# A change to a kernel

A Trainium2 kernel in raw Bass for eight cores. Each change is traced through the code before it is run; then its result is given, and at the end why.

## The inputs

From the reference program:

~~~python
D_MODEL = 1024
BATCH = 8
SEQ = 2048
DEPTH = 1
DEC_BATCH = 128
DEC_SEQ = 1
MIX_WIDTH = 2 * D_MODEL
CONV_CH = MIX_WIDTH // 2
CONV_GROUPS = 16
SHORT_CONV_W = 3
SSM_CH = MIX_WIDTH - CONV_CH
SSM_HEAD_DIM = 64
SSM_HEADS = SSM_CH // SSM_HEAD_DIM
SSM_GROUPS = 2
SSM_STATE = 128
SSM_CONV_W = 4
SSM_CHUNK = 128
XBC_CH = SSM_CH + 2 * SSM_GROUPS * SSM_STATE
IN_COLS = 3 * CONV_CH + SSM_CH + XBC_CH + SSM_HEADS
D_FF = 4 * D_MODEL
ALPHA = (2 * DEPTH) ** 0.25
BETA = (8 * DEPTH) ** -0.25
LN_EPS = 1e-5
RMS_EPS = 1e-5
def setup_inputs(seed: int = 0) -> dict:
    key = jax.random.key(seed)
    ks = jax.random.split(key, 32)
    f32 = jnp.float32
    nrm = lambda k, shape, s: jax.random.normal(k, shape, f32) * s
    dt0 = jnp.exp(jax.random.uniform(ks[20], (DEPTH, SSM_HEADS), f32, np.log(1e-3), np.log(1e-1)))
    return {
        'x_prompt': nrm(ks[0], (BATCH, SEQ, D_MODEL), 1.0),
        'x_sample': nrm(ks[1], (DEC_BATCH, DEC_SEQ, D_MODEL), 1.0),
        'state_conv': nrm(ks[2], (DEPTH, DEC_BATCH, SHORT_CONV_W - 1, CONV_CH), 1.0),
        'state_ssm_conv': nrm(ks[3], (DEPTH, DEC_BATCH, SSM_CONV_W - 1, XBC_CH), 1.0),
        'state_ssm': nrm(ks[4], (DEPTH, DEC_BATCH, SSM_HEADS, SSM_HEAD_DIM, SSM_STATE), 0.1),
        'c_prompt': nrm(ks[5], (BATCH, D_MODEL), 1.0),
        'c_sample': nrm(ks[6], (DEC_BATCH, D_MODEL), 1.0),
        'w_ada': nrm(ks[7], (DEPTH, D_MODEL, 6 * D_MODEL), 0.1 * D_MODEL ** -0.5),
        'b_ada': nrm(ks[8], (DEPTH, 6 * D_MODEL), 0.01),
        'w_in': nrm(ks[9], (DEPTH, D_MODEL, IN_COLS), D_MODEL ** -0.5),
        'conv_w': nrm(ks[10], (DEPTH, SHORT_CONV_W, CONV_CH), SHORT_CONV_W ** -0.5),
        'conv_norm_w': 1.0 + nrm(ks[11], (DEPTH, CONV_CH), 0.02),
        'ssm_conv_w': nrm(ks[12], (DEPTH, SSM_CONV_W, XBC_CH), SSM_CONV_W ** -0.5),
        'ssm_conv_b': nrm(ks[13], (DEPTH, XBC_CH), 0.01),
        'dt_bias': dt0 + jnp.log(-jnp.expm1(-dt0)),
        'a_log': jnp.log(jax.random.uniform(ks[14], (DEPTH, SSM_HEADS), f32, 1.0, 16.0)),
        'd_skip': 1.0 + nrm(ks[15], (DEPTH, SSM_HEADS), 0.02),
        'ssm_norm_w': 1.0 + nrm(ks[16], (DEPTH, SSM_CH), 0.02),
        'w_out': nrm(ks[17], (DEPTH, MIX_WIDTH, D_MODEL), BETA * MIX_WIDTH ** -0.5),
        'ln1_g': 1.0 + nrm(ks[18], (DEPTH, D_MODEL), 0.02),
        'ln1_b': nrm(ks[19], (DEPTH, D_MODEL), 0.01),
        'w_up': nrm(ks[21], (DEPTH, D_MODEL, D_FF), D_MODEL ** -0.5),
        'w_down': nrm(ks[22], (DEPTH, D_FF, D_MODEL), BETA * D_FF ** -0.5),
        'ln2_g': 1.0 + nrm(ks[23], (DEPTH, D_MODEL), 0.02),
        'ln2_b': nrm(ks[24], (DEPTH, D_MODEL), 0.01),
    }
~~~

## The kernel

This version passes the check below. Parts that the changes do not touch are left out, as marked.

~~~python
import numpy as np
from contextlib import ExitStack
import concourse.bass as bass
import concourse.mybir as mybir
from concourse.bass_utils import run_bass_kernel_spmd
F32 = mybir.dt.float32
BF16 = mybir.dt.bfloat16
AF = mybir.ActivationFunctionType
ALU = mybir.AluOpType
AX = mybir.AxisListType
T = 2048
NS = 16
NTOK = T + NS
ALPHA = 2.0 ** 0.25
LN_EPS = 1e-5 / (ALPHA * ALPHA)
RMS_EPS = 1e-5
NSLOT = 5
# ... lines 18 to 20 left out
V_BADA, V_CW, V_CNW, V_SCW, V_SCB = 0, 48, 72, 80, 128
V_L1G, V_L1B, V_L2G, V_L2B = 140, 148, 156, 164
V_DCH, V_ALCH, V_DTBCH, V_SNWCH = 172, 180, 188, 196
# ... lines 24 to 28 left out
def bc(ap, shape):
    return ap.broadcast_to(shape)
def mm(pe, out, pairs):
    last = None
    for i, (l, m) in enumerate(pairs):
        last = pe.matmul(out, lhsT=l, rhs=m, start=(i == 0), stop=(i == len(pairs) - 1))
    return last
def heads(ap):
    return ap.rearrange("p (h x) -> p h x", x=64)
def build_program():
    nc = bass.Bass("TRN2", target_bir_lowering=False)
    din = lambda n, sh: nc.dram_tensor(n, sh, F32, kind="ExternalInput").ap()
    dout = lambda n, sh: nc.dram_tensor(n, sh, F32, kind="ExternalOutput").ap()
    xT_d = din("xT", [4, 128, 4096])
    xsT_d = din("xsT", [128, 8 * NS])
    cT_d = din("cT", [128, 8 * 17])
# ... lines 45 to 50 stand in the diff
    cst_d = din("consts", [128, NC_])
    yT_d = dout("yT", [4, 128, 4096])
    ysT_d = dout("ysT", [128, 8 * NS])
# ... lines 54 to 56 left out
    ncs_d = dout("ncs", [128, 8 * NS * 2])
    nscs_d = dout("nscs", [128, 12 * NS * 3])
    nss_d = dout("nss", [NS, 128, 1024])
    bc_d = nc.dram_tensor("bc_rows", [NS, 512], F32, kind="Internal").ap()
    with ExitStack() as es:
        sem = lambda n: es.enter_context(nc.semaphore(n))
        sb = lambda n, sh, dt=F32: es.enter_context(nc.sbuf_tensor("s_" + n, sh, dt))
# ... lines 64 to 67 left out
        vecs = sb("vecs", [128, NV])
        cst = sb("cst", [128, NC_])
        mod = sb("mod", [128, 48, 17])
        cTf = sb("cTf", [128, 8, 17])
        cTb = sb("cTb", [128, 8, 17], BF16)
# ... lines 73 to 76 left out
        DI = sb("DI", [128, 8, 128], BF16)
# ... lines 78 to 82 left out
        wdt = sb("wdt", [128, 8, 16], BF16)
        A2 = sb("A2", [128, 8])
        B2 = sb("B2", [128, 8])
# ... lines 86 to 88 left out
        stsc = sb("stsc", [128, 12, NS, 3])
# ... lines 90 to 93 left out
        small = sb("small", [128, 64])
        psum = es.enter_context(nc.psum_tensor("pb", [128, 4096], F32))
        psumb = psum.bitcast(BF16)
        pb = [psum[:, i * 512:(i + 1) * 512] for i in range(8)]
# ... lines 98 to 103 left out
        r2f = lambda off, n: R2[:, off:off + n]
        r2b = lambda off, n: R2b[:, 2 * off:2 * off + n]
# ... lines 106 to 108 left out
        ones = cst[:, C_ONES:C_ONES + 128]
        blocks = []
        def addblk(d):
# ... lines 112 to 118 stand in the diff
                B_XBC.append(addblk(D_XBC + n))
            for _ in range(3 if n < 6 else 1):
                B_ADA.append(addblk(D_ADA + len(B_ADA)))
        B_Z = [addblk(D_Z + c) for c in range(4)]
        B_CONV = [[addblk(D_CONV + 3 * kb + g) for g in range(3)] for kb in range(4)]
        B_OUT = {}
        for cb, h in ((1, 1), (2, 0), (2, 1), (3, 0), (3, 1)):
            B_OUT[cb, h] = addblk(D_OUT + 2 * cb + h)
        B_UP, B_DN = [], []
        for q in range(4):
# ... lines 129 to 138 stand in the diff
        d_out = sem("d_out")
        d_wo = [sem(f"d_wo{i}") for i in range(3)]
        d_x = [sem(f"d_x{i}") for i in range(7)]
        c_act, c_dve = sem("c_act"), sem("c_dve")
        mm_ada, modv, u_act, u_dve, us_ok = sem("mm_ada"), sem("modv"), sem("u_act"), sem("u_dve"), sem("us_ok")
        mm_x, mm_xs, ac0, a_tail, tap, halo, silu, xsc, cs_ok, xcs_ok, l_ns, mm_dt, dts_ok = (
            sem(n) for n in ("mm_x", "mm_xs", "ac0", "a_tail", "tap", "halo", "silu", "xsc", "cs_ok", "xcs_ok", "l_ns", "mm_dt", "dts_ok"))
        p_dt, sp_dve, sp_act, p_cum, ac_act, ac_dve, v_a3, p_a3, a_a3 = (
            sem(n) for n in ("p_dt", "sp_dve", "sp_act", "p_cum", "ac_act", "ac_dve", "v_a3", "p_a3", "a_a3"))
        p_xT, p_bT, p_cb, p_row, p_seg, p_y, p_st, p_z, p_ss = (sem(n) for n in ("p_xT", "p_bT", "p_cb", "p_row", "p_seg", "p_y", "p_st", "p_z", "p_ss"))
        a_xt, a_btok, a_E, a_L, a_sbf, a_th, a_sq, a_rs = (sem(n) for n in ("a_xt", "a_btok", "a_E", "a_L", "a_sbf", "a_th", "a_sq", "a_rs"))
        v_xd, v_m, v_sadd, v_z, v_gate, v_fin, v_s0 = (sem(n) for n in ("v_xd", "v_m", "v_sadd", "v_z", "v_gate", "v_fin", "v_s0"))
        l_xw, l_ce, l_dec = sem("l_xw"), sem("l_ce"), sem("l_dec")
        sm_dve, sm_act, p_sT, a_bx, l_sd, v_st, p_zs, zs_ok, p_sn = (sem(n) for n in ("sm_dve", "sm_act", "p_sT", "a_bx", "l_sd", "v_st", "p_zs", "zs_ok", "p_sn"))
        p_g, p_h, p_b, p_q, a_gcs, a_cB, a_sqc, a_rsc, v_pf, v_cA, v_gb, v_ymc, v_cz, l_ncp, l_ncs = (
            sem(n) for n in ("p_g", "p_h", "p_b", "p_q", "a_gcs", "a_cB", "a_sqc", "a_rsc", "v_pf", "v_cA", "v_gb", "v_ymc", "v_cz", "l_ncp", "l_ncs"))
        mm_o, v_xs, v_dns = (sem(n) for n in ("mm_o", "v_xs", "v_dns"))
        LN = [dict((n, sem(f"{n}{j}")) for n in ("v_x", "a_lsq", "p_mean", "p_msq", "v_stat", "a_rstd", "v_ln", "l_ln", "a_ln", "v_sv")) for j in range(2)]
# ... lines 157 to 166 stand in the diff
        late_ada = lambda c: pb[7][:, 320 + (c - 16 - 6 * grp_of(c)) * 17:337 + (c - 16 - 6 * grp_of(c)) * 17]
        xdt = [R1[:, i * 1024:(i + 1) * 1024] for i in range(2)]
        xTb = R1[:, 2048:3072]
# ... lines 170 to 177 left out
        zs = [r2f(4096 + i * 2048, 2048).rearrange("p (k t) -> p k t", t=256) for i in range(2)]
        sel = r2b(8192, 2048)[0:48, :].rearrange("p (h s) -> p h s", s=128)
        nsel = r2b(9216, 2048)[0:48, :].rearrange("p (h s) -> p h s", s=128)
        Mh = [r2b(10240 + i * 1024, 2048).rearrange("p (h s) -> p h s", s=128) for i in range(2)]
        CE = [r2b(12288 + i * 1024, 2048).rearrange("p (h s) -> p h s", s=128) for i in range(2)]
# ... lines 183 to 206 left out
        Xt.append(R2[:, 16384:16512].rearrange("p (k t) -> p k t", t=NS))
        X1 = lambda kd, t0, n: Xt[t0 // 512][:, kd, t0 % 512:t0 % 512 + n]
        wo3 = [r2b(13312 + i * 1024, 2048).rearrange("p (k c) -> p k c", c=256) for i in range(3)]
# ... lines 210 to 217 left out
        ysTr = ysT_d.rearrange("p (k t) -> p k t", t=NS)
        iters = [(kb, cc, i) for kb in range(4) for cc in range(2) for i in range(5)]
        NI = len(iters)
        sample_at = lambda s: 2 * (s // 5) + (s % 5) // 2 if s < NI and s % 5 in (1, 3) else None
# ... lines 222 to 228 stand in the diff
        for n, b in enumerate(B_Z):
            used_up[b] = (p_zs, 1)
# ... lines 231 to 249 left out
        h_ready = [[q * 40 + 1 + max(g for g, (f, t) in enumerate(up_order(q)) if t == i) for i in range(5)] for q in range(4)]
        wout = lambda cb, h, kk, cc: (wo3[2 * cb + h] if 2 * cb + h < 3 else wslot(B_OUT[cb, h]))[:, kk, cc * 128:(cc + 1) * 128]
        loaded = lambda b: (d_w[b % NSLOT], 16 * (b // NSLOT + 1))
        wslot = lambda b: ring[b % NSLOT]
        col = lambda b, kk, cc: wslot(b)[:, kk, cc * 128:(cc + 1) * 128]
        def load_blocks(pool, b0, b1):
            for b in range(b0, b1):
                if b >= NSLOT:
                    pool.wait_ge(*used_up[b - NSLOT])
                pool.dma_start(out=wslot(b)[:, :, :], in_=blocks[b]).then_inc(d_w[b % NSLOT], 16)
        def pe_program(pe):
            def modulation(blk0, blk1):
                for c in range(2 * blk0, 2 * blk1):
# ... lines 263 to 274 stand in the diff
                if cc == 0 and h == 0:
                    pe.wait_ge(*loaded(b))
                if n >= 3:
                    pe.wait_ge(tap, 3 * (n - 2))
                    pe.wait_ge(a_tail, n - 2)
                for i in (2 * h, 2 * h + 1):
                    if kx == 0:
                        pe.wait_ge(u_act, 4 * (i + 1))
                        pe.wait_ge(u_dve, 4 * (i + 1))
                    last = mm(pe, xps[n % 3][:, (i % 2) * 512:(i % 2 + 1) * 512], [(col(b, kk, cc), Uv[:, kk, i * 512:(i + 1) * 512]) for kk in range(8)])
                last.then_inc(mm_x, 1)
                if n >= 8 and n % 4 == 1:
                    pe.wait_ge(modv, 2 + n // 4 - 1)
                if h == 1:
                    if kx == 0:
                        pe.wait_ge(us_ok, 2)
                    mm(pe, pb[7][:, kx * 16:(kx + 1) * 16], [(col(b, kk, cc), Uv[:, kk, T:NTOK]) for kk in range(8)]).then_inc(mm_xs, 1)
                if n == 4:
                    pe.wait_ge(d_wdt, 16)
# ... lines 294 to 300 stand in the diff
                    mm(pe, pb[6][:, 256:512], [(ones, dta)]).then_inc(p_cum, 1)
# ... lines 302 to 309 stand in the diff
                    for c in range(8):
                        last = pe.transpose(out=pbb[6][0:48, c * 128:(c + 1) * 128], in_=A3[:, q * 8 + c, :], identity=identb[:])
                    last.then_inc(p_a3, 1)
# ... lines 313 to 327 stand in the diff
                for j in range(4):
                    last = pe.matmul(pb[2][:, j * 128:(j + 1) * 128], lhsT=sel[:, 4 * q + j, :], rhs=acs3[:, c * 128:(c + 1) * 128], start=True, stop=True)
                last.then_inc(p_row, 1)
            def segs(c, q):
# ... lines 332 to 335 left out
                for j in range(4):
                    last = pe.matmul(pb[3][:, j * 128:(j + 1) * 128], lhsT=sel[:, 4 * q + j, :], rhs=acs3[:, c * 128:(c + 1) * 128], start=False, stop=(j == 3))
                last.then_inc(p_seg, 1)
            def gate_proj(c, u):
# ... lines 340 to 345 left out
                pe.wait_ge(*loaded(B_Z[ku]))
                for cc in range(2):
                    last = mm(pe, pb[7][:, cc * 256:(cc + 1) * 256], [(col(B_Z[ku], kk, cc), Uv[:, kk, (c // 2) * 256:(c // 2 + 1) * 256]) for kk in range(8)])
                last.then_inc(p_z, 1)
            def state(m, g):
# ... lines 351 to 353 left out
                mm(pe, pb[6][:, :], [(Btok[m % 2][:, g * 128:(g + 1) * 128], xdtw[m % 2][:, g * 512:(g + 1) * 512])]).then_inc(p_st, 1)
            def out_heads(m, g):
# ... lines 356 to 360 left out
                for kx in range(4 * g, 4 * g + 4):
                    cs = slice((kx % 4) * 128, (kx % 4 + 1) * 128)
                    pe.matmul(pb[4 + g][:, cs], lhsT=DI[:, kx, :], rhs=ymix[:, 8 + kx, m * 128:(m + 1) * 128], start=True, stop=False)
                    for h2 in range(2):
# ... lines 365 to 367 left out
                        last = pe.matmul(pb[4 + g][ps, cs], lhsT=Sbf[:, hs], rhs=CE[m % 2][:, h, :], start=False, stop=True)
                last.then_inc(p_y, 1)
            for c in range(18):
                m = c - 1
                if c < 16:
# ... lines 373 to 375 left out
                    for kx in range(8):
                        last = pe.transpose(out=pbb[0][:, kx * 128:(kx + 1) * 128], in_=ymix[:, 8 + kx, ts_], identity=identb[:])
                    last.then_inc(p_xT, 1)
                    if c >= 1:
                        pe.wait_ge(v_m, 4 * c)
# ... lines 381 to 386 stand in the diff
                        last = pe.matmul(pb[1][:, g * 128:(g + 1) * 128], lhsT=BCT[:, g, ts_], rhs=BCT[:, 2 + g, ts_], start=True, stop=True)
                    last.then_inc(p_cb, 1)
# ... lines 389 to 397 left out
                if c >= 3 and c % 2 == 1:
# ... lines 399 to 402 left out
                    for g in range(2):
                        last = mm(pe, pb[7][:, g * 256:(g + 1) * 256], [(onesb[:], sqp[:, 4 * g + kk, :]) for kk in range(4)])
                    last.then_inc(p_ss, 1)
# ... lines 406 to 409 left out
                if c == 16:
                    pe.wait_ge(v_z, 32)
                    for k in range(8):
                        last = mm(pe, pb[7][:, k * 16:(k + 1) * 16], [(col(B_Z[k // 2], kk, k % 2), Uv[:, kk, T:NTOK]) for kk in range(8)])
                    last.then_inc(p_zs, 1)
# ... lines 415 to 422 left out
            for k in range(4):
                last = pe.transpose(out=pb[0][0:16, k * 128:(k + 1) * 128], in_=xcs[:, 8 + k, :], identity=ident)
# ... lines 425 to 427 left out
            for s in range(NI + 2):
                if s < NI:
                    kb, cc, i = iters[s]
# ... lines 431 to 440 left out
                if 0 <= s - 1 < NI:
                    kb, cc, i = iters[s - 1]
# ... lines 443 to 464 left out
            for p, (t0, n) in enumerate(ORDER1):
                for kd in range(8):
                    cb, cc = divmod(kd, 2)
# ... lines 468 to 475 left out
                    if p == 0 and kd == 3:
                        pe.wait_ge(sm_act, 7)
                        for gr in range(2):
                            last = mm(pe, pb[7][:, gr * 16:(gr + 1) * 16], [(onesb[:], sqs[:, 4 * gr + kk, :]) for kk in range(4)])
# ... lines 480 to 486 left out
            for q in range(4):
                for j, (f, t) in enumerate(up_order(q)):
                    b, cc = B_UP[q][f // 2], f % 2
# ... lines 490 to 503 left out
                    mm(pe, bank_up(q, j)[:, 0:n], [(col(b, kk, cc), Vv[:, kk, t0:t0 + n]) for kk in range(8)]).then_inc(mm_up, 1)
                    if q == 0 and j == 1:
                        ln_stats(LN[0], 4, ORDER1)
                for j, (kd, t0, n) in enumerate(dn_order(q)):
                    b, cc = B_DN[q][kd // 2], kd % 2
                    g = q * 40 + j
                    if cc == 0 and j in (kd * 5, kd):
                        pe.wait_ge(*loaded(b))
# ... lines 512 to 514 left out
                    mm(pe, bank_dn(q, j)[:, 0:n], [(col(b, kk, cc), HQ[:, kk, t0:t0 + n]) for kk in range(8)]).then_inc(mm_dn, 1)
# ... lines 516 to 518 left out
        def act_program(act):
            A = lambda out, in_, func=AF.Copy, **kw: act.activation(out=out, in_=in_, func=func, **kw)
            act.wait_ge(d_cT, 16)
            A(cTb[:], cTf[:]).then_inc(c_act, 1)
# ... lines 523 to 529 left out
            act.wait_ge(modv, 2)
            for i in range(4):
                act.wait_ge(d_xin[i], 16)
                for kk in range(0, 8, 2):
                    A(Uv[:, kk, i * 512:(i + 1) * 512], xin[i][:, kk, :], AF.Identity, scale=mod[:, 8 + kk, 0:1], bias=mod[:, kk, 0:1]).then_inc(u_act, 1)
            def silu_of(n):
                kx, h = SEQ[n]
                act.wait_ge(tap, 3 * n + 3)
                if h == 1:
                    act.wait_ge(halo, 3 * kx + 3)
                out = ymix[:, 8 + kx, h * 1024:(h + 1) * 1024] if kx < 8 else BCT[:, kx - 8, h * 1024:(h + 1) * 1024]
                A(out, xac[n % 3], AF.Silu, bias=vecs[:, V_SCB + kx:V_SCB + kx + 1]).then_inc(silu, 1)
            for n, (kx, h) in enumerate(SEQ):
                act.wait_ge(mm_x, n + 1)
                if n >= 3:
                    act.wait_ge(silu, n - 2)
                A(xac[n % 3], xps[n % 3], AF.Copy, scale=vecs[:, V_SCW + 36 + kx:V_SCW + 37 + kx]).then_inc(ac0, 1)
                if h == 0 and kx >= 4:
                    act.wait_ge(halo, 3 * (kx - 3))
                A(small[:, (kx % 4) * 4:(kx % 4) * 4 + 3] if h == 0 else nscp_sb[:, kx, :], xps[n % 3][:, 1021:1024]).then_inc(a_tail, 1)
                if n >= 1:
                    silu_of(n - 1)
                if n == 8:
                    act.wait_ge(sp_dve, 1)
                    A(spt[1], spt[0], AF.Abs).then_inc(sp_act, 1)
                    act.wait_ge(sp_act, 1)
# ... lines 556 to 578 stand in the diff
                Q = 4 * c + q
                act.wait_ge(p_row, Q + 1)
                if Q >= 2:
# ... lines 582 to 655 left out
            def sample_bx(j):
# ... lines 657 to 660 left out
                for k in range(8):
                    last = A(T1s[:, k * 128:(k + 1) * 128], BCb[j % 2][:, (k // 4) * 128:(k // 4 + 1) * 128], AF.Copy, scale=xdts[:, k, j:j + 1])
                last.then_inc(a_bx, 1)
            act.wait_ge(v_cz, 2)
            for s in range(NI + 2):
                if s < NI:
                    kb, cc, i = iters[s]
# ... lines 668 to 756 left out
        def dve_program(dve):
            def tt(out, in0, in1, op):
                return dve.tensor_tensor(out=out, in0=in0, in1=in1, op=op)
            def ts(out, in0, s1, s2=None, op0=ALU.mult, op1=None):
                if op1 is None:
                    return dve.tensor_scalar(out=out, in0=in0, scalar1=s1, scalar2=None, op0=op0)
                return dve.tensor_scalar(out=out, in0=in0, scalar1=s1, scalar2=s2, op0=op0, op1=op1)
            def stt(out, in0, s, in1, op0=ALU.mult, op1=ALU.add):
                return dve.scalar_tensor_tensor(out=out, in0=in0, scalar=s, in1=in1, op0=op0, op1=op1)
            dve.wait_ge(d_cst, 16)
            dve.wait_ge(d_vecs, 16)
            for kx in range(8):
                last = ts(DI[:, kx, :], ident, vecs[:, V_DCH + kx:V_DCH + kx + 1])
            last.then_inc(c_dve, 1)
            ts(maskb[:], bc(cst[:, C_MGT:C_MGT + 128].unsqueeze(1), [128, 4, 128]), MASKED).then_inc(c_dve, 1)
            dve.wait_ge(c_act, 6)
            ts(aneg[:], aneg[:], -1.0).then_inc(c_dve, 1)
            ts(anegch[:], anegch[:], -1.0).then_inc(c_dve, 1)
# ... lines 775 to 791 stand in the diff
                src = (pb[7][:, 320:320 + (c1 - c0) * 17].rearrange("p (c x) -> p c x", x=17) if grp
                       else pb[5][:, :].rearrange("p (c x) -> p c x", x=32)[:, :, 0:17])
                tt(mod[:, c0:c1, :], src, bc(vecs[:, V_BADA + c0:V_BADA + c1].unsqueeze(2), [128, c1 - c0, 17]), ALU.add).then_inc(modv, 1)
            mod_bias(0)
            dve.wait_ge(modv, 1)
            ts(mod[:, 8:16, :], mod[:, 8:16, :], 1.0, op0=ALU.add).then_inc(modv, 1)
            dve.wait_ge(modv, 2)
            for i in range(4):
                dve.wait_ge(d_xin[i], 16)
                for kk in range(1, 8, 2):
                    ts(Uv[:, kk, i * 512:(i + 1) * 512], xin[i][:, kk, :], mod[:, 8 + kk, 0:1], mod[:, kk, 0:1], ALU.mult, ALU.add).then_inc(u_dve, 1)
                if i == 0:
                    dve.wait_ge(d_xs, 16)
# ... lines 805 to 826 stand in the diff
                    dve.tensor_copy(out=dtr, in_=pb[6][0:16, 256:272]).then_inc(dts_ok, 1)
                if n == 9:
                    dve.wait_ge(sp_act, 3)
                    ts(spt[0], spt[0], 0.0, op0=ALU.max).then_inc(sp_dve, 1)
                    dve.wait_ge(sp_dve, 2)
                    tt(dtall, spt[0], spt[1], ALU.add).then_inc(sp_dve, 1)
# ... lines 833 to 839 stand in the diff
                    dve.tensor_copy(out=A3[:, :, 0:16], in_=d3(acs)).then_inc(v_a3, 1)
                    dve.wait_ge(v_a3, 1)
                    tt(r1, d3(acs), A3[:, :, 0:16], ALU.subtract).then_inc(v_a3, 1)
                    dve.wait_ge(v_a3, 2)
                    dve.tensor_copy(out=A3[:, :, 16:32], in_=r1).then_inc(v_a3, 1)
                    dve.wait_ge(v_a3, 3)
# ... lines 846 to 868 stand in the diff
                for kx in range(kx0, kx0 + 4):
                    stt(ymix[:, 8 + kx, P * 256:(P + 1) * 256], zs[P % 2][:, kx, :], vecs[:, V_SNWCH + kx:V_SNWCH + kx + 1], rstdp[:, kx // 4, :],
                        ALU.mult, ALU.mult).then_inc(v_fin, 1)
            def gate_silu(c, u):
# ... lines 873 to 877 left out
                stt(zs[(c // 2) % 2][:, 2 * ku:2 * ku + 2, :], th, 1.0, pb[7][:, :].rearrange("p (k t) -> p k t", t=256), ALU.add, ALU.mult).then_inc(v_z, 1)
            def weigh(c, q):
# ... lines 880 to 883 left out
                tt(Mh[c % 2][:, 4 * q:4 * q + 4, :], Lq[q % 2], bc(pb[1][:, (q // 2) * 128:(q // 2 + 1) * 128].unsqueeze(1), [128, 4, 128]), ALU.mult).then_inc(v_m, 1)
            def add_state(m, g):
# ... lines 886 to 888 left out
                tt(half, pb[6][:, :], half, ALU.add).then_inc(v_sadd, 1)
# ... lines 890 to 894 left out
            for c in range(20):
# ... lines 896 to 898 left out
                if c < 16:
# ... lines 900 to 902 left out
                    tt(heads(xdt[c % 2]), heads(pbb[0][:, 0:1024]), bc(dtall[:, c * 16:(c + 1) * 16].unsqueeze(2), [128, 16, 64]), ALU.mult).then_inc(v_xd, 1)
# ... lines 904 to 911 left out
                    weigh(c, 2)
                    weigh(c, 3)
# ... lines 914 to 919 stand in the diff
            dve.wait_ge(p_y, 32)
            dve.wait_ge(p_seg, 64)
            dve.wait_ge(l_xw, 16)
            tt(t13, dts[:], bc(vecs[:, V_DTBCH:V_DTBCH + 8].unsqueeze(2), [128, 8, NS]), ALU.add).then_inc(sm_dve, 1)
            dve.wait_ge(sm_act, 3)
            ts(t1s, t1s, 0.0, op0=ALU.max).then_inc(sm_dve, 1)
            dve.wait_ge(sm_dve, 2)
            tt(k2(dtch), t1s, t2s, ALU.add).then_inc(sm_dve, 1)
            dve.wait_ge(sm_dve, 3)
            tt(dAch, dtch, bc(anegch[:, :].unsqueeze(2), [128, 8, NS]), ALU.mult).then_inc(sm_dve, 1)
            tt(xdts, xcs[:, 0:8, :], dtch, ALU.mult).then_inc(sm_dve, 1)
            def sample_state(j):
# ... lines 932 to 934 left out
                tt(Sj, Sj, T1s, ALU.add).then_inc(v_st, 1)
                dve.wait_ge(v_st, 3 * j + 1)
                tt(T1s.rearrange("p (g k n) -> p g k n", g=2, k=4), Sj.rearrange("p (g k n) -> p g k n", g=2, k=4), bc(C.unsqueeze(2), [128, 2, 4, 128]), ALU.mult).then_inc(v_st, 1)
                dve.wait_ge(v_st, 3 * j + 2)
                dve.tensor_reduce(out=ysm[:, :, j], in_=T1s.rearrange("p (k n) -> p k n", n=128), axis=AX.X, op=ALU.add).then_inc(v_st, 1)
# ... lines 940 to 942 left out
            for s in range(NI + 2):
                if s < NI:
                    kb, cc, i = iters[s]
# ... lines 946 to 1069 left out
            for q in range(4):
# ... lines 1071 to 1082 left out
                for j, (kd, t0, n) in enumerate(dn_order(q)):
# ... lines 1084 to 1086 left out
                    if n > NS:
                        stt(X, bank_dn(q, j)[:, 0:n], mod[:, 40 + kd, 0:1], X).then_inc(v_res, 1)
                    else:
                        if g >= 40:
                            dve.wait_ge(v_res, (q - 1) * 40 + 5 * kd + 5)
                        tt(dts[:, kd, :], bank_dn(q, j)[:, 0:n], mod[:, 40 + kd, 1:17], ALU.mult).then_inc(v_dns, 1)
                        dve.wait_ge(v_dns, q * 8 + kd + 1)
                        tt(X, X, dts[:, kd, :], ALU.add).then_inc(v_res, 1)
# ... lines 1095 to 1107 left out
            ln_moments(LN[1], 5, ORDER2)
            ln_shift(LN[1], 5, ORDER2)
            dve.wait_ge(LN[1]["v_stat"], 24)
# ... lines 1111 to 1120 stand in the diff
            pool.wait_ge(u_act, 12)
# ... lines 1122 to 1128 stand in the diff
            for c in range(17):
                m = c - 1
                if c >= 1:
                    if m >= 1:
                        pool.wait_ge(a_sbf, 2 * m)
                    pool.tensor_tensor(out=heads(Sst), in0=heads(Sst), in1=bc(dec[:, m * 16:(m + 1) * 16].unsqueeze(2), [128, 16, 64]), op=ALU.mult).then_inc(l_dec, 1)
                if c < 16:
# ... lines 1136 to 1138 left out
                    pool.tensor_tensor(out=heads(xdtw[c % 2]), in0=heads(xTb), in1=bc(wst[:, c * 16:(c + 1) * 16].unsqueeze(2), [128, 16, 64]), op=ALU.mult).then_inc(l_xw, 1)
                    for q in range(4):
# ... lines 1141 to 1143 left out
                        pool.tensor_tensor(out=CE[c % 2][:, 4 * q:4 * q + 4, :], in0=Eq[q % 2],
                                           in1=bc(BCT[:, 2 + q // 2, c * 128:(c + 1) * 128].unsqueeze(1), [128, 4, 128]), op=ALU.mult).then_inc(l_ce, 1)
# ... lines 1146 to 1152 left out
            for kb in range(4):
                for cc in range(2):
                    k = kb * 2 + cc
                    for j in (2 * k, 2 * k + 1):
                        pool.wait_ge(d_st[j % 2], 16 * (j // 2 + 1))
                        pool.tensor_tensor(out=Stb[j % 2], in0=Stb[j % 2], in1=bc(dAch[:, :, j].unsqueeze(2), [128, 8, 128]), op=ALU.mult).then_inc(l_sd, 1)
# ... lines 1159 to 1165 left out
            def ln_adds(L, p, order):
                n = order[p][1]
                pool.wait_ge(L["v_stat"], 4 * p + 4)
                for kk in range(8):
                    xn = lt1[(8 * p + kk) % 4][:, 0:n]
                    pool.wait_ge(L["v_ln"], 8 * p + kk + 1)
                    pool.tensor_tensor(out=xn, in0=xn, in1=lnmr[p % 2][:, 0:n], op=ALU.add).then_inc(L["l_ln"], 1)
            for p in range(4):
                ln_adds(LN[0], p, ORDER1)
            load_blocks(pool, B_UP[0][0], B_DN[0][0] + 1)
            ln_adds(LN[0], 4, ORDER1)
            load_blocks(pool, B_DN[0][1], len(blocks))
            for p in range(6):
                ln_adds(LN[1], p, ORDER2)
        def sp_program(sp):
            tile_kt = lambda d, i: d[i].rearrange("p (k t) -> p k t", t=512)
            sp.dma_start(out=cTf[:], in_=cT_d.rearrange("p (k j) -> p k j", j=17)).then_inc(d_cT, 16)
# ... lines 1183 to 1192 stand in the diff
            sp.wait_ge(l_ns, 1)
            sp.dma_start(out=nscp_d, in_=nscp_sb[:].rearrange("p a b -> p (a b)")).then_inc(d_out, 16)
            sp.dma_start(out=nscs_d, in_=nscs_sb[:].rearrange("p a b c -> p (a b c)")).then_inc(d_out, 16)
# ... lines 1196 to 1203 left out
            sp.wait_ge(cs_ok, 8)
# ... lines 1205 to 1251 left out
def kernel(x_prompt, x_sample, state_conv, state_ssm_conv, state_ssm, c_prompt, c_sample,
# ... lines 1253 to 1261 left out
    vecs = np.zeros((128, NV), np.float32)
    vecs[:, V_BADA:V_BADA + 48] = _fm(b_ada, 48)
    for tap in range(3):
        vecs[:, V_CW + tap * 8:V_CW + tap * 8 + 8] = _fm(conv_w[tap], 8)
    vecs[:, V_CNW:V_CNW + 8] = _fm(conv_norm_w, 8)
    for tap in range(4):
# ... lines 1268 to 1280 left out
    consts = np.zeros((128, NC_), np.float32)
    idx = np.arange(128)
    consts[:, C_ID:C_ID + 128] = np.eye(128, dtype=np.float32)
# ... lines 1284 to 1287 left out
    consts[0:48, C_SEL:C_SEL + 16] = np.tile(np.eye(16, dtype=np.float32), (3, 1))
# ... lines 1289 to 1291 left out
    seq += [in_b[g * 4 + kb][None] for kb in range(4) for g in (1, 2, 0)]
    seq += [out_b[h][cb][None] for cb in range(4) for h in range(2)]
# ... lines 1294 to 1299 stand in the diff
    in_maps = []
    for b in range(8):
        js = slice(16 * b, 16 * b + 16)
        stc = state_conv[0, js]
        stsc = state_ssm_conv[0, js]
        in_maps.append({
            "xT": tiles(x_prompt[b].T),
            "xsT": runs(x_sample[js, 0, :].T),
            "cT": runs(np.concatenate([c_prompt[b:b + 1], c_sample[js]], axis=0).T),
# ... lines 1309 to 1315 stand in the diff
        _CACHE["nc"] = build_program()
    res = run_bass_kernel_spmd(_CACHE["nc"], in_maps, core_ids=list(range(8)))
    R = res.results
    y_prompt = np.stack([R[b]["yT"].reshape(4, 128, 8, 512).transpose(0, 3, 2, 1).reshape(2048, 1024) for b in range(8)]).astype(np.float32)
    y_sample = np.concatenate([R[b]["ysT"].reshape(128, 8, 16).transpose(2, 1, 0).reshape(16, 1024) for b in range(8)], axis=0)[:, None, :].astype(np.float32)
    ncp = np.stack([R[b]["ncp"].reshape(128, 8, 2).transpose(2, 1, 0).reshape(2, 1024) for b in range(8)])[None]
    nscp = np.stack([R[b]["nscp"].reshape(128, 12, 3).transpose(2, 1, 0).reshape(3, 1536) for b in range(8)])[None]
    nsp = np.stack([R[b]["nsp"].reshape(128, 16, 64).transpose(1, 2, 0) for b in range(8)])[None]
    ncs = np.concatenate([R[b]["ncs"].reshape(128, 8, 16, 2).transpose(2, 3, 1, 0).reshape(16, 2, 1024) for b in range(8)], axis=0)[None]
    nscs = np.concatenate([R[b]["nscs"].reshape(128, 12, 16, 3).transpose(2, 3, 1, 0).reshape(16, 3, 1536) for b in range(8)], axis=0)[None]
    nss = np.concatenate([R[b]["nss"].reshape(16, 128, 8, 128).transpose(0, 2, 1, 3).reshape(16, 16, 64, 128) for b in range(8)], axis=0)[None]
    c = lambda a: np.ascontiguousarray(a, dtype=np.float32)
    return (c(y_prompt), c(y_sample), c(ncp), c(nscp), c(nsp), c(ncs), c(nscs), c(nss))
~~~

## The check

Each version is built for the chip and then run in the instruction-level simulator with its race detector on. The run must end, and the outputs must be finite and agree with the reference within bounds. A version can fail by a data race, a semaphore race, a deadlock, NaN or inf, wrong values, a read of memory that it has not written, or a refusal by the build. The simulator fills memory that was never written with NaN and refuses most reads of bytes that still belong to an earlier tile. The race detector takes semaphore waits and drains, with what follows from them, as order. Queue order serves between TensorE's matmuls and transposes, except in the row-tile case below; on another engine it does not order a compute instruction's write after an earlier compute instruction's read, whatever the distance. It also counts as data races, when nothing orders them, two engines on one PSUM bank and 32-partition quadrant, reads included; two matmuls from different row tiles of one tiling mode into one bank and quadrant; and two Pool instructions in which different Q7 cores both read or both write the same 16 partitions, the cores being counted from each operand's start partition. A wait on an engine's compute instruction covers its earlier compute instructions. Most reads of SBUF or PSUM bytes last written under another tensor's name are refused, padding included.

## Change 1, to the kernel above

~~~diff
--- before.py
+++ after.py
@@ -45,6 +45,7 @@
     stc_d = din("stc", [128, 8 * NS * 2])
     stsc_d = din("stsc", [128, 12 * NS * 3])
     sts_d = din("sts", [NS, 128, 1024])
+    wada_d = din("wada", [4, 128, 4096])
     wblk_d = din("wblk", [86, 128, 2048])
     wdt_d = din("wdt", [128, 128])
     vecs_d = din("vecs", [128, NV])
@@ -112,7 +113,7 @@
             blocks.append(wblk_d[d].rearrange("p (k c) -> p k c", c=256))
             return len(blocks) - 1
         D_ADA, D_XBC, D_Z, D_CONV, D_OUT, D_MLP = 0, 24, 30, 34, 46, 54
-        B_ADA = [addblk(D_ADA + c) for c in range(8)]
+        B_ADA = [None] * 8
         B_XBC = [addblk(D_XBC)]
         for n in range(1, 7):
             if n < 6:
@@ -129,10 +130,11 @@
             B_UP.append([addblk(D_MLP + 8 * q + i) for i in range(4)])
             B_DN.append([addblk(D_MLP + 8 * q + 4 + i) for i in range(4)])
         SEQ = [(kx, h) for h in range(2) for kx in range(4)] + [(kx, h) for kx in range(4, 12) for h in range(2)]
-        LATE = [1 if n >= 5 and n % 4 else 0 for n in range(24)]
+        LATE = [1 if n >= 5 and n % 4 else 0 for n in range(21)] + [2, 2, 0]
         d_vecs, d_cst, d_cT, d_xs, d_stc, d_stsc, d_wdt = (sem("d_" + n) for n in ("vecs", "cst", "cT", "xs", "stc", "stsc", "wdt"))
         d_w = [sem(f"d_w{i}") for i in range(NSLOT)]
         d_xin = [sem(f"d_xin{i}") for i in range(4)]
+        d_ada = [sem(f"d_ada{i}") for i in range(4)]
         d_st = [sem(f"d_st{i}") for i in range(2)]
         d_bc = [sem(f"d_bc{i}") for i in range(3)]
         d_nss = [sem(f"d_nss{i}") for i in range(2)]
@@ -157,10 +159,11 @@
         mm_up, a_rl, v_h, mm_dn, v_res = sem("mm_up"), sem("a_rl"), sem("v_h"), sem("mm_dn"), sem("v_res")
         xin = [x.rearrange("p (k t) -> p k t", t=512) for x in (R1f[:, 0:4096], R1f[:, 4096:8192], r2f(12320, 4096), R1f[:, 12352:16448])]
         ustmp = xcs[:, 0:8, :]
+        ada0 = r2b(0, 16384).rearrange("p (b k c) -> p b k c", k=8, c=256)
         BCT = r2b(0, 4 * T).rearrange("p (k t) -> p k t", t=T)
         xps = [psum[:, i * 1024:(i + 1) * 1024] for i in range(3)]
         xac = [r2f(4096 + i * 1024, 1024) for i in range(3)]
-        cs1, cs2 = (r2f(7680 + i * 192, 192).rearrange("p (k j) -> p k j", j=NS) for i in range(2))
+        cs1, cs2 = (r2f(11300 + i * 192, 192).rearrange("p (k j) -> p k j", j=NS) for i in range(2))
         E16 = r2f(10240, 1024)[0:16, :].rearrange("p (h x) -> p h x", x=64)
         dtr = r2f(11264, 16)[0:16, :]
         grp_of = lambda c: min((c - 16) // 6, 4)
@@ -222,7 +225,7 @@
         taps_before = [sum(2 if i < 4 else 3 for (_, _, i) in iters[:s]) for s in range(NI + 1)]
         full_before = [sum(1 for (_, _, i) in iters[:s] if i < 4) for s in range(NI + 1)]
         used_up = {}
-        for n, b in enumerate(B_ADA):
+        for n, b in list(enumerate(B_ADA))[8:]:
             used_up[b] = (mm_ada, n + 1)
         for n, b in enumerate(B_XBC):
             used_up[b] = (mm_xs, 2 * (n + 1))
@@ -263,12 +266,17 @@
                     b, cc = B_ADA[c // 2], c % 2
                     if cc == 0:
                         pe.wait_ge(*loaded(b))
-                    out = pb[5][:, c * 32:c * 32 + 17] if c < 16 else late_ada(c)
-                    last = mm(pe, out, [(col(b, kk, cc), cTb[:, kk, :]) for kk in range(8)])
+                    last = mm(pe, late_ada(c), [(col(b, kk, cc), cTb[:, kk, :]) for kk in range(8)])
                     if cc == 1:
                         last.then_inc(mm_ada, 1)
             pe.wait_ge(c_act, 1)
-            modulation(0, 8)
+            for n in range(8):
+                if n % 2 == 0:
+                    pe.wait_ge(d_ada[n // 2], 16)
+                for cc in range(2):
+                    c = 2 * n + cc
+                    last = mm(pe, pb[5][:, c * 32:c * 32 + 17], [(ada0[:, n, kk, cc * 128:(cc + 1) * 128], cTb[:, kk, :]) for kk in range(8)])
+                last.then_inc(mm_ada, 1)
             late = 8
             for n, (kx, h) in enumerate(SEQ):
                 b, cc = B_XBC[kx // 2], kx % 2
@@ -294,7 +302,7 @@
                     for c in range(16):
                         mm(pe, pb[6][:, c * 16:(c + 1) * 16], [(Uv[:, kk, c * 128:(c + 1) * 128], wdt[:, kk, :]) for kk in range(8)])
                     mm(pe, pb[6][0:16, 256:272], [(wdt[:, kk, :], Uv[:, kk, T:NTOK]) for kk in range(8)]).then_inc(p_dt, 1)
-                if n == 10:
+                if n == 12:
                     pe.wait_ge(ac_dve, 1)
                     pe.wait_ge(dts_ok, 1)
                     mm(pe, pb[6][:, 0:256], [(mle, dta)]).then_inc(p_cum, 1)
@@ -302,8 +310,8 @@
                     for k in range(8):
                         last = pe.matmul(pb[7][:, 192 + k * 16:208 + k * 16], lhsT=E16[:, 2 * k:2 * k + 2, :], rhs=dtr, start=True, stop=True)
                     last.then_inc(mm_dt, 1)
-                if n in (16, 18):
-                    q = (n - 16) // 2
+                if n in (19, 21):
+                    q = (n - 19) // 2
                     pe.wait_ge(v_a3, 5)
                     if q == 1:
                         pe.wait_ge(a_a3, 1)
@@ -313,15 +321,10 @@
                 if LATE[n]:
                     modulation(late, late + LATE[n])
                     late += LATE[n]
-            modulation(late, 24)
             pe.wait_ge(ac_dve, 3)
-            pe.wait_ge(silu, 24)
-            pe.wait_ge(a_tail, 24)
+            pe.wait_ge(silu, 23)
+            pe.wait_ge(a_tail, 23)
             pe.wait_ge(v_s0, 4)
-            pe.wait_ge(modv, 7)
-            pe.wait_ge(a_a3, 2)
-            pe.wait_ge(dts_ok, 2)
-            pe.wait_ge(xsc, 1)
             def rows(c, q):
                 if 4 * c + q >= 1:
                     pe.wait_ge(a_E, 4 * c + q)
@@ -381,6 +384,13 @@
                     for g in range(2):
                         last = pe.transpose(out=pbb[1][:, 512 + g * 128:512 + (g + 1) * 128], in_=BCT[:, g, ts_], identity=identb[:])
                     last.then_inc(p_bT, 1)
+                    if c == 0:
+                        pe.wait_ge(modv, 7)
+                        pe.wait_ge(dts_ok, 2)
+                        pe.wait_ge(xsc, 1)
+                        pe.wait_ge(a_a3, 2)
+                    if c == 7:
+                        pe.wait_ge(silu, 24)
                     gate_proj(c, 0)
                     pe.wait_ge(a_btok, c + 1)
                     for g in range(2):
@@ -556,23 +566,23 @@
                     A(spt[1], spt[1], AF.Exp, scale=-1.0).then_inc(sp_act, 1)
                     act.wait_ge(sp_act, 2)
                     A(spt[1], spt[1], AF.Ln, bias=1.0).then_inc(sp_act, 1)
-                if n == 12:
+                if n == 14:
                     act.wait_ge(p_cum, 2)
                     A(acs, pb[6][:, 0:256]).then_inc(ac_act, 1)
                     A(dec, pb[6][:, 256:512], AF.Exp).then_inc(ac_act, 1)
-                if n == 15:
+                if n == 17:
                     act.wait_ge(ac_dve, 2)
                     A(wst, wst, AF.Exp, scale=-1.0).then_inc(ac_act, 1)
-                if n in (18, 20):
-                    q = (n - 18) // 2
+                if n in (21, 23):
+                    q = (n - 21) // 2
                     act.wait_ge(p_a3, q + 1)
                     A(acs3[:, q * 1024:(q + 1) * 1024], pbb[6][0:48, 0:1024]).then_inc(a_a3, 1)
-            silu_of(23)
             act.wait_ge(mm_xs, 12)
             act.wait_ge(modv, 7)
             A(nscs_sb[:, :, :, 2], pb[7][:, 0:192].rearrange("p (k j) -> p k j", j=NS)).then_inc(xsc, 1)
             act.wait_ge(mm_dt, 1)
             A(dts[:].rearrange("p a b -> p (a b)"), pb[7][:, 192:320]).then_inc(dts_ok, 1)
+            silu_of(23)
             act.wait_ge(cs_ok, 8)
             A(xcs[:], cs1, AF.Silu).then_inc(xcs_ok, 1)
             def exp_rows(c, q):
@@ -775,17 +785,6 @@
             for out, sign in ((sel, 1.0), (nsel, -1.0)):
                 ts(out, bc(cst[0:48, C_SEL:C_SEL + 16].unsqueeze(2), [48, 16, 128]), sign).then_inc(v_s0, 1)
             ts(E16, bc(cst[0:16, C_ID:C_ID + 16].unsqueeze(2), [16, 16, 64]), 1.0).then_inc(c_dve, 1)
-            wb = lambda k: bc(vecs[:, V_SCW + k * 12:V_SCW + k * 12 + 12].unsqueeze(2), [128, 12, NS])
-            dve.wait_ge(d_stsc, 16)
-            tt(cs1, stsc[:, :, :, 0], wb(0), ALU.mult).then_inc(cs_ok, 1)
-            for k in (1, 2):
-                if k == 2:
-                    dve.wait_ge(cs_ok, 3)
-                tt(cs2, stsc[:, :, :, k], wb(k), ALU.mult).then_inc(cs_ok, 1)
-                dve.wait_ge(cs_ok, 2 * k)
-                tt(cs1, cs1, cs2, ALU.add).then_inc(cs_ok, 1)
-            dve.wait_ge(cs_ok, 5)
-            tt(cs1, cs1, bc(vecs[:, V_SCB:V_SCB + 12].unsqueeze(2), [128, 12, NS]), ALU.add).then_inc(cs_ok, 1)
             def mod_bias(grp):
                 dve.wait_ge(mm_ada, (8, 11, 14, 17, 20, 24)[grp])
                 c0, c1 = (0, 16, 22, 28, 34, 40, 48)[grp:grp + 2]
@@ -805,22 +804,28 @@
                     tt(ustmp, xs[:], mod[:, 8:16, 1:17], ALU.mult).then_inc(us_ok, 1)
                     dve.wait_ge(us_ok, 1)
                     tt(Uv[:, :, T:NTOK], ustmp, mod[:, 0:8, 1:17], ALU.add).then_inc(us_ok, 1)
+            wb = lambda k: bc(vecs[:, V_SCW + k * 12:V_SCW + k * 12 + 12].unsqueeze(2), [128, 12, NS])
+            dve.wait_ge(d_stsc, 16)
+            tt(cs1, stsc[:, :, :, 0], wb(0), ALU.mult).then_inc(cs_ok, 1)
+            for k in (1, 2):
+                if k == 2:
+                    dve.wait_ge(cs_ok, 3)
+                tt(cs2, stsc[:, :, :, k], wb(k), ALU.mult).then_inc(cs_ok, 1)
+                dve.wait_ge(cs_ok, 2 * k)
+                tt(cs1, cs1, cs2, ALU.add).then_inc(cs_ok, 1)
+            dve.wait_ge(cs_ok, 5)
+            tt(cs1, cs1, bc(vecs[:, V_SCB:V_SCB + 12].unsqueeze(2), [128, 12, NS]), ALU.add).then_inc(cs_ok, 1)
             d3 = lambda ap: ap.rearrange("p (c h) -> p c h", h=16)
             for n, (kx, h) in enumerate(SEQ):
                 w = lambda k: vecs[:, V_SCW + k * 12 + kx:V_SCW + k * 12 + kx + 1]
                 ac, ps = xac[n % 3], xps[n % 3]
-                if n >= 8 and n % 4 == 0:
-                    mod_bias(n // 4 - 1)
+                if n in (8, 12, 16, 20, 23):
+                    mod_bias(n // 4 - 1 if n < 23 else 5)
                 dve.wait_ge(a_tail, n + 1)
                 for d in (1, 2, 3):
                     if d > 1:
                         dve.wait_ge(tap, 3 * n + d - 1)
                     stt(ac[:, d:1024], ps[:, 0:1024 - d], w(3 - d), ac[:, d:1024]).then_inc(tap, 1)
-                if h == 1:
-                    tail = small[:, (kx % 4) * 4:(kx % 4) * 4 + 3]
-                    for d in (1, 2, 3):
-                        dve.wait_ge(*(tap, 3 * n + 3) if d == 1 else (halo, 3 * kx + d - 1))
-                        stt(ac[:, 0:d], tail[:, 3 - d:3], w(3 - d), ac[:, 0:d]).then_inc(halo, 1)
                 if n == 6:
                     dve.wait_ge(p_dt, 1)
                     tt(d3(spt[0]), d3(pb[6][:, 0:256]), bc(vecs[:, V_DTB:V_DTB + 16].unsqueeze(1), [128, 16, 16]), ALU.add).then_inc(sp_dve, 1)
@@ -833,7 +838,7 @@
                     dve.wait_ge(sp_dve, 3)
                     dve.wait_ge(c_dve, 5)
                     tt(d3(dta), d3(dtall), bc(aneg[:, :].unsqueeze(1), [128, 16, 16]), ALU.mult).then_inc(ac_dve, 1)
-                if n == 13:
+                if n == 15:
                     dve.wait_ge(ac_act, 2)
                     tt(wst, acs, pb[6][:, 256:512], ALU.subtract).then_inc(ac_dve, 1)
                     r1, r2 = d3(spt[0]), d3(spt[1])
@@ -846,23 +851,13 @@
                     tt(r2, r1, A3[:, :, 16:32], ALU.subtract).then_inc(v_a3, 1)
                     dve.wait_ge(v_a3, 4)
                     dve.tensor_copy(out=A3[:, :, 32:48], in_=r2).then_inc(v_a3, 1)
-                if n == 16:
+                if n == 18:
                     dve.wait_ge(ac_act, 3)
                     tt(wst, wst, dtall, ALU.mult).then_inc(ac_dve, 1)
-            mod_bias(5)
             dve.wait_ge(xsc, 1)
             tt(cs2, nscs_sb[:, :, :, 2], wb(3), ALU.mult).then_inc(cs_ok, 1)
             dve.wait_ge(cs_ok, 7)
             tt(cs1, cs1, cs2, ALU.add).then_inc(cs_ok, 1)
-            dve.wait_ge(modv, 7)
-            ts(mod[:, 32:40, :], mod[:, 32:40, :], 1.0, op0=ALU.add).then_inc(modv, 1)
-            ts(mod[:, 16:24, :], mod[:, 16:24, :], 1.0, 1.0 / ALPHA, op0=ALU.add, op1=ALU.mult).then_inc(modv, 1)
-            ts(mod[:, 40:48, :], mod[:, 40:48, :], 1.0, 1.0 / ALPHA, op0=ALU.add, op1=ALU.mult).then_inc(modv, 1)
-            dve.wait_ge(modv, 10)
-            tt(A2[:], vecs[:, V_L1G:V_L1G + 8], mod[:, 32:40, 0], ALU.mult).then_inc(modv, 1)
-            tt(B2[:], vecs[:, V_L1B:V_L1B + 8], mod[:, 32:40, 0], ALU.mult).then_inc(modv, 1)
-            dve.wait_ge(modv, 12)
-            tt(B2[:], B2[:], mod[:, 24:32, 0], ALU.add).then_inc(modv, 1)
             dve.wait_ge(ac_dve, 3)
             def finish(P, kx0):
                 dve.wait_ge(a_rs, 2 * P + 2)
@@ -914,6 +909,15 @@
                 if 1 <= c <= 16:
                     add_state(m, 1)
                     gate(m, 1)
+            dve.wait_ge(modv, 7)
+            ts(mod[:, 32:40, :], mod[:, 32:40, :], 1.0, op0=ALU.add).then_inc(modv, 1)
+            ts(mod[:, 16:24, :], mod[:, 16:24, :], 1.0, 1.0 / ALPHA, op0=ALU.add, op1=ALU.mult).then_inc(modv, 1)
+            ts(mod[:, 40:48, :], mod[:, 40:48, :], 1.0, 1.0 / ALPHA, op0=ALU.add, op1=ALU.mult).then_inc(modv, 1)
+            dve.wait_ge(modv, 10)
+            tt(A2[:], vecs[:, V_L1G:V_L1G + 8], mod[:, 32:40, 0], ALU.mult).then_inc(modv, 1)
+            tt(B2[:], vecs[:, V_L1B:V_L1B + 8], mod[:, 32:40, 0], ALU.mult).then_inc(modv, 1)
+            dve.wait_ge(modv, 12)
+            tt(B2[:], B2[:], mod[:, 24:32, 0], ALU.add).then_inc(modv, 1)
             k2 = lambda ap: ap.rearrange("p k j -> p (k j)")
             t13, t23 = (x.rearrange("p (k j) -> p k j", j=NS) for x in (t1s, t2s))
             dve.wait_ge(v_fin, 64)
@@ -1111,10 +1115,14 @@
             for kk in range(8):
                 ln_scale(LN[1], 5, kk, ORDER2, freed2)
         def pool_program(pool):
-            load_blocks(pool, 0, 5)
+            for i in range(4):
+                pool.dma_start(out=r2b(2048 * i, 4096), in_=wada_d[i]).then_inc(d_ada[i], 16)
             pool.dma_start(out=wdt[:], in_=wdt_d.rearrange("p (k c) -> p k c", c=16)).then_inc(d_wdt, 16)
-            load_blocks(pool, 5, B_XBC[1] + 1)
-            pool.wait_ge(d_xin[2], 16)
+            pool.wait_ge(mm_ada, 8)
+            load_blocks(pool, B_XBC[0], B_XBC[0] + 1)
+            pool.wait_ge(d_xin[1], 16)
+            load_blocks(pool, B_XBC[1], B_XBC[1] + 1)
+            pool.wait_ge(d_xin[3], 16)
             load_blocks(pool, B_XBC[1] + 1, B_XBC[2])
             pool.wait_ge(d_stsc, 16)
             pool.tensor_copy(out=nscs_sb[:, :, :, 0:2], in_=stsc[:, :, :, 1:3]).then_inc(l_ns, 1)
@@ -1122,7 +1130,19 @@
             pool.wait_ge(u_dve, 12)
             pool.memset(Sst, 0.0).then_inc(v_s0, 1)
             pool.memset(Sbf, 0.0).then_inc(v_s0, 1)
-            load_blocks(pool, B_XBC[2], B_Z[3] + 1)
+            nxt = B_XBC[2]
+            for n, (kx, h) in enumerate(SEQ):
+                if h == 1:
+                    ac, tail = xac[n % 3], small[:, (kx % 4) * 4:(kx % 4) * 4 + 3]
+                    pool.wait_ge(a_tail, n + 1)
+                    for d in (1, 2, 3):
+                        pool.wait_ge(*(tap, 3 * n + 3) if d == 1 else (halo, 3 * kx + d - 1))
+                        pool.scalar_tensor_tensor(out=ac[:, 0:d], in0=tail[:, 3 - d:3], scalar=vecs[:, V_SCW + (3 - d) * 12 + kx:V_SCW + (3 - d) * 12 + kx + 1],
+                                                  in1=ac[:, 0:d], op0=ALU.mult, op1=ALU.add).then_inc(halo, 1)
+                if n in (4, 6, 10, 14, 18, 22):
+                    load_blocks(pool, nxt, nxt + (1 if n == 4 else 4))
+                    nxt += 1 if n == 4 else 4
+            assert nxt == B_Z[3] + 1
             nxt = B_Z[3] + 1
             pool.wait_ge(v_s0, 4)
             pool.wait_ge(ac_dve, 3)
@@ -1183,10 +1203,10 @@
             sp.dma_start(out=vecs[:], in_=vecs_d).then_inc(d_vecs, 16)
             sp.dma_start(out=cst[:], in_=cst_d).then_inc(d_cst, 16)
             sp.dma_start(out=xs[:], in_=xsT_d.rearrange("p (k j) -> p k j", j=NS)).then_inc(d_xs, 16)
+            sp.wait_ge(d_ada[2], 16)
+            for i in range(4):
+                sp.dma_start(out=xin[i], in_=tile_kt(xT_d, i)).then_inc(d_xin[i], 16)
             sp.dma_start(out=stsc[:].rearrange("p a b c -> p (a b c)"), in_=stsc_d).then_inc(d_stsc, 16)
-            for i in range(4):
-                sp.wait_ge(*loaded(B_ADA[(3, 5, 6, 7)[i]]))
-                sp.dma_start(out=xin[i], in_=tile_kt(xT_d, i)).then_inc(d_xin[i], 16)
             sp.dma_start(out=stc[:].rearrange("p a b c -> p (a b c)"), in_=stc_d).then_inc(d_stc, 16)
             sp.wait_ge(a_tail, 24)
             sp.wait_ge(xsc, 1)
@@ -1294,6 +1314,7 @@
     for q in range(4):
         seq += [up_b[q * 4:q * 4 + 4], dn_b[q]]
     wblk = np.ascontiguousarray(np.concatenate(seq, axis=0))
+    wada = np.ascontiguousarray(wblk[0:8].reshape(4, 2, 128, 2048).transpose(0, 2, 1, 3).reshape(4, 128, 4096))
     wdt = np.ascontiguousarray(w_in[:, 5632:5648].reshape(8, 128, 16).transpose(1, 0, 2).reshape(128, 128))
     tiles = lambda xT: np.ascontiguousarray(xT.reshape(8, 128, 4, 512).transpose(2, 1, 0, 3).reshape(4, 128, 4096))
     runs = lambda xT: np.ascontiguousarray(xT.reshape(8, 128, -1).transpose(1, 0, 2).reshape(128, -1))
@@ -1309,7 +1330,7 @@
             "stc": np.ascontiguousarray(stc.reshape(16, 2, 8, 128).transpose(3, 2, 0, 1).reshape(128, -1)),
             "stsc": np.ascontiguousarray(stsc.reshape(16, 3, 12, 128).transpose(3, 2, 0, 1).reshape(128, -1)),
             "sts": np.ascontiguousarray(state_ssm[0, js].reshape(16, 8, 128, 128).transpose(0, 2, 1, 3).reshape(16, 128, 1024)),
-            "wblk": wblk, "wdt": wdt,
+            "wada": wada, "wblk": wblk, "wdt": wdt,
             "vecs": vecs, "consts": consts,
         })
     if "nc" not in _CACHE:
~~~

### Trace

1. Hunks in order.
 - `wada_d`: new DRAM input [4,128,4096].
 - `B_ADA = [None] * 8`: the first 8 modulation blocks leave the ring, so every ring index drops by 8.
 - `LATE`: now 12 ones, then 2, 2, 0 at n=21, 22, 23. Semaphores `d_ada` are added.
 - `ada0` is R2 words 0..8192; `cs1`/`cs2` move from 7680 to 11300.
 - `used_up` skips the None entries.
 - PE: early modulation reads `ada0`; the `p_cum`/`mm_dt` block moves from n=10 to 12; the A3 transposes move from 16/18 to 19/21; tail modulation is removed; the waits on `modv`, `dts_ok`, `xsc`, `a_a3` move to c=0 and the last `silu` wait to c=7.
 - ACT: the stages shift and `silu_of(23)` comes later.
 - DVE: the cs chain comes later, the halo ops go to Pool, `mod_bias(5)` goes to n=23, and the A2/B2 work goes after the scan.
 - Pool: new loads, the halo loop, staged ring loads. SP: x loads wait on `d_ada[2]`. Host: `wada`.

2. `wada` layout. `reshape(4, 2, 128, 2048).transpose(0, 2, 1, 3)` puts blocks 2i and 2i+1 side by side per partition. Pool writes `r2b(2048 * i, 4096)`, which is bf16 elements 4096i..4096i+4096, and `ada0[:, n]` is elements 2048n onward, so block n falls in load n//2. PE waits `d_ada[n // 2]` at even n. The fp32-to-bf16 cast is issued from GpSimd, where the Trainium skill's DMA page puts casts. This agrees.

3. Overlays on words 0..8192. `xac` (4096..7168) is first written by ACT after `mm_x` 1, which follows all early modulation on PE. `BCT` is written later still. `sel` begins at 8192, so the early DVE writes miss `ada0`. The old cs position 7680 would have collided; 11300..11684 clears `dtr` (ends 11280) and `xin[2]` (starts 12320). It lies inside `Mh[1]`, whose first write is `weigh(1, ...)`, after ACT's row exponentials, which come after the `xcs` read in ACT's queue. The exact wait inside `weigh` is left out, as are the overlays at lines 170 to 177.

4. Ring indices: XBC0=0, XBC1=1, ADA8..10=2..4, XBC2=5, ADA 6..8, XBC3=9, ADA 10..12, XBC4=13, ADA 14..16, XBC5=17, ADA 18..20, ADA23=21, Z=22..25. Pool loads 0, 1, 2..4, then 5 at n=4 and four each at n=6, 10, 14, 18, 22, ending at 26 = `B_Z[3] + 1`. The assert holds.

5. Could Pool block on PE work that needs Pool? At n=4, block 5 waits `mm_xs` 2, posted at PE n=5, which needs only `tap` 9 and `a_tail` 3. At n=6, block 6 waits `mm_xs` 4 and block 9 `mm_ada` 11, both from PE n=7, which needs `tap` 15 and `a_tail` 5; these need no later halo. At n=10 the loads need PE n=11, hence `tap` 27. At n=22 they need `mm_xs` 12 from PE n=23, hence `tap` 63 and `a_tail` 21; ACT at n=20 needs `silu` 18, whose halos precede the blocked point. PE's wait for XBC5 (17) at n=20 is met by the n=14 loads. No cycle appears.

6. Halo on Pool: `wait_ge(a_tail, n + 1)` covers `small`, and `tap` 3n+3 covers all three DVE taps; the chain `halo` 3kx+d-1 orders the in-place writes. `silu_of` waits 3kx+3. Operands are SBUF fp32 starting at partition 0, so each core keeps its own partitions. `vecs` is covered through DVE's taps. Sound.

7. `mm_ada` counts: 8 early; n=5,6,7 give 9..11; n=9,10,11 give 12..14; 13..15 give 17; 17..19 give 20; 21 gives 22; 22 gives 24. `mod_bias` waits (8, 11, 14, 17, 20, 24) are all reachable.

8. Bank 7. The late modulation results are in `pb[7][:, 320:...]`, and `mod_bias(grp)` on DVE reads them. PE also writes bank 7 in the `mm_xs` matmuls at h==1 and in the `mm_dt` matmuls to `pb[7][:, 192 + k * 16:...]`. What keeps PE out while DVE reads? The line `if n >= 8 and n % 4 == 1: pe.wait_ge(modv, 2 + n // 4 - 1)`, at n=9, 13, 17, 21. For group 1: DVE n=8 reads after `mm_ada` 11 from PE n=7; PE n=8 has h=0 and no bank 7 write; n=9 waits `modv` 3. Groups 3 and 4 follow the same pattern: PE n=16 and n=20 do not touch bank 7.

9. Group 2 with the moved block. DVE n=12 runs `mod_bias(2)` after `mm_ada` 14, posted at the end of PE n=11. PE n=12 is h=0, but it now holds the `mm_dt` matmuls. Its waits are the block load, `tap` 30, `a_tail` 10, `ac_dve` 1 and `dts_ok` 1. `tap` 30 is DVE n=9's last tap; `ac_dve` 1 is in the n==9 block; `dts_ok` 1 is in n==6. All precede DVE n=12. The `modv` 4 wait stands only at PE n=13. So the DVE read of bank 7 and the eight matmuls into bank 7 have no order either way: `mod_bias(2)` waits for n=11 only. At the old n=10 they came before `mm_ada` 14, hence before the read. The columns differ (192..320 against 320..422), yet the Trainium skill's PSUM page counts bank and quadrant, not address, and both cover 128 partitions.

10. Group 5. DVE n=23 reads bank 7 after `mm_ada` 24, posted at PE n=22. PE n=23 is (11, 1), so h==1 writes `pb[7][:, 176:192]`. Its waits are `tap` 63 and `a_tail` 21; 23 % 4 is 3, so no `modv` wait. `modv` 7 is awaited only at c=0. This is a second unordered pair on the same bank.

11. Other moved waits. PE's first bank 7 write in the scan, `gate_proj(0, 0)`, stands after `modv` 7, `dts_ok` 2 and `xsc` 1; ACT's bank 7 reads wait `modv` 7 and `mm_xs` 12. For bank 6, the transposes at n=19 wait `v_a3` 5, which follows DVE's `wst` read and ACT's two reads. These hold.

12. Weighing: no deadlock or build fault was found, and the data layout is right. Two pairs of accesses to PSUM bank 7 lack any order, the `mm_dt` matmuls at n=12 against `mod_bias(2)` and the n=23 sample matmuls against `mod_bias(5)`. The detector goes by order, so timing should not hide them. The first is met at n=12. The forecast is a data race by PSUM bank conflict.

Verdict before the run: it fails with a data race (chance of passing: 4 in 100).

### Result

The version was refused by the build.

~~~text
ValueError: I-14672: Engine Pool is invalid for TensorScalarPtr instruction. Must be DVE. A scalar_tensor_tensor runs only on the Vector engine (DVE), and the compiler refuses the program. Use nc.vector.scalar_tensor_tensor
  line 1337, in kernel: _CACHE["nc"] = build_program()
  line 1263, in build_program: block.gpsimd(pool_program)
  line 1140, in pool_program: pool.scalar_tensor_tensor(out=ac[:, 0:d], in0=tail[:, 3 - d:3], scalar=vecs[:, V_SCW + (3 - d) * 12 + kx:V_SCW + (3 - d) * 12 + kx + 1],
~~~

## Trying a fix

The build refuses line 1140, `pool.scalar_tensor_tensor`: message I-14672 says Pool is invalid for TensorScalarPtr, which must be DVE. Change 1 set this off by moving the halo products and sums from `dve` to `pool`. A repair must keep them on Pool in permitted form, such as the `tensor_tensor` used for `Sst`. Each step becomes a product and a sum; this try gives them six product columns and a semaphore. `stsc` likely serves as scratch: its printed reads end with DVE's cs chain, before the awaited `tap`, and Pool's copy, covered by `l_ns` 1. Separate `[kx, d-1]` columns avoid reuse. No other printed Pool line has this slip. Steps 9 and 10 of the trace also stand: bank 7 needs `modv` 4 before the n=12 `mm_dt` matmuls and `modv` 7 before the n=23 sample matmuls.

~~~diff
--- before.py
+++ after.py
@@ -151,5 +151,5 @@
         a_xt, a_btok, a_E, a_L, a_sbf, a_th, a_sq, a_rs = (sem(n) for n in ("a_xt", "a_btok", "a_E", "a_L", "a_sbf", "a_th", "a_sq", "a_rs"))
         v_xd, v_m, v_sadd, v_z, v_gate, v_fin, v_s0 = (sem(n) for n in ("v_xd", "v_m", "v_sadd", "v_z", "v_gate", "v_fin", "v_s0"))
-        l_xw, l_ce, l_dec = sem("l_xw"), sem("l_ce"), sem("l_dec")
+        l_xw, l_ce, l_dec, l_hp = sem("l_xw"), sem("l_ce"), sem("l_dec"), sem("l_hp")
         sm_dve, sm_act, p_sT, a_bx, l_sd, v_st, p_zs, zs_ok, p_sn = (sem(n) for n in ("sm_dve", "sm_act", "p_sT", "a_bx", "l_sd", "v_st", "p_zs", "zs_ok", "p_sn"))
         p_g, p_h, p_b, p_q, a_gcs, a_cB, a_sqc, a_rsc, v_pf, v_cA, v_gb, v_ymc, v_cz, l_ncp, l_ncs = (
@@ -294,4 +294,6 @@
                 if n >= 8 and n % 4 == 1:
                     pe.wait_ge(modv, 2 + n // 4 - 1)
+                if n == 23:
+                    pe.wait_ge(modv, 7)
                 if h == 1:
                     if kx == 0:
@@ -308,4 +310,5 @@
                     mm(pe, pb[6][:, 0:256], [(mle, dta)]).then_inc(p_cum, 1)
                     mm(pe, pb[6][:, 256:512], [(ones, dta)]).then_inc(p_cum, 1)
+                    pe.wait_ge(modv, 4)
                     for k in range(8):
                         last = pe.matmul(pb[7][:, 192 + k * 16:208 + k * 16], lhsT=E16[:, 2 * k:2 * k + 2, :], rhs=dtr, start=True, stop=True)
@@ -1131,4 +1134,5 @@
             pool.memset(Sst, 0.0).then_inc(v_s0, 1)
             pool.memset(Sbf, 0.0).then_inc(v_s0, 1)
+            pool.wait_ge(l_ns, 1)
             nxt = B_XBC[2]
             for n, (kx, h) in enumerate(SEQ):
@@ -1136,8 +1140,13 @@
                     ac, tail = xac[n % 3], small[:, (kx % 4) * 4:(kx % 4) * 4 + 3]
                     pool.wait_ge(a_tail, n + 1)
+                    pool.wait_ge(tap, 3 * n + 3)
                     for d in (1, 2, 3):
-                        pool.wait_ge(*(tap, 3 * n + 3) if d == 1 else (halo, 3 * kx + d - 1))
-                        pool.scalar_tensor_tensor(out=ac[:, 0:d], in0=tail[:, 3 - d:3], scalar=vecs[:, V_SCW + (3 - d) * 12 + kx:V_SCW + (3 - d) * 12 + kx + 1],
-                                                  in1=ac[:, 0:d], op0=ALU.mult, op1=ALU.add).then_inc(halo, 1)
+                        wcol = V_SCW + (3 - d) * 12 + kx
+                        pool.tensor_tensor(out=stsc[:, kx, d - 1, 0:d], in0=tail[:, 3 - d:3], in1=bc(vecs[:, wcol:wcol + 1], [128, d]), op=ALU.mult).then_inc(l_hp, 1)
+                    for d in (1, 2, 3):
+                        pool.wait_ge(l_hp, 3 * kx + d)
+                        if d > 1:
+                            pool.wait_ge(halo, 3 * kx + d - 1)
+                        pool.tensor_tensor(out=ac[:, 0:d], in0=ac[:, 0:d], in1=stsc[:, kx, d - 1, 0:d], op=ALU.add).then_inc(halo, 1)
                 if n in (4, 6, 10, 14, 18, 22):
                     load_blocks(pool, nxt, nxt + (1 if n == 4 else 4))
~~~

Pool now issues only `tensor_tensor` for the halo. The `l_hp` count reaches 3kx+d in SEQ order, and `halo` keeps its totals. `modv` 4 and 7 come from DVE before it needs anything of PE n=12 or n=23, so no cycle appears. The main risks are a left-out later use of `stsc`, an overlay in the left-out lines that meets the moved `cs1` or `ada0`, and left-out waits that relied on the old halo order. They weigh moderately. Chance of passing: 70 in 100.

The patched version passed the check.

The run confirms that Pool accepts the `tensor_tensor` pairs and that `stsc` serves as scratch, which the try had guessed over left-out lines; the patched version was not run on a chip. The patch cures the refusal and keeps the halo on Pool. The try's "must" holds only for the aim of the change: putting the halo back on DVE, as the message advises, would also lift the refusal, but would undo that part of it. The two `modv` waits were not tested alone; they give up any overlap of those bank 7 matmuls with `mod_bias(2)` and `mod_bias(5)`.

## Why change 1 failed

The rule that decides the case comes from the message: the fused operation belongs to the Vector engine alone. `build_program` raises at the first such call, n=4 (`SEQ[4]` is (0, 1)), d=1, so no wait or bank was judged. In the passing kernel the same arithmetic stood in `dve_program`, through `stt`, on the permitted engine.

On a chip. The build refuses this version, so no program exists and nothing reaches a chip.

The trace in hindsight. Step 6 went wrong. It closed the Pool halo as "Sound" from its waits and "SBUF fp32 starting at partition 0", never asking whether Pool accepts `scalar_tensor_tensor`. The printed code gave a warning: Pool's printed compute was `tensor_tensor`, `tensor_copy` and `memset`, while the fused form appeared only under `dve`. Step 12's "no deadlock or build fault was found" inherited the gap, and its forecast of a data race named the wrong kind of failure.

The bank 7 pairs of steps 9 and 10 are a likely second fault, which no run has shown: the failing version was refused before any race could be judged, and the patched version already holds the waits that order both pairs. Step 8's general question was right.

Step 2 holds: `wada_d[i]` is fp32, and the casting load is issued from GpSimd.

To carry over. When a change moves an operation from the Vector engine to Pool, check first that Pool accepts that instruction, before its waits and partitions; `scalar_tensor_tensor` is refused there, while a product and a sum as two `tensor_tensor` instructions were accepted in the patched version.
